# A change to a kernel

A Trainium2 kernel in raw Bass. Each change is traced through the code before it is run; then its result is given, and at the end why.

## The inputs

From the reference program:

~~~python
D_MODEL = 2048
BATCH = 1
SEQ = 256
DEPTH = 2
GRID_W = 64
CTX_LEN = 256
D_MLSTM = D_MODEL // 2
N_MLSTM_HEADS = 4
MLSTM_HEAD_DIM = D_MLSTM // N_MLSTM_HEADS
MLSTM_CHUNK = 64
QK_CONV = 3
N_DIR = 2
D_POOL = D_MODEL - D_MLSTM
POOL_WINDOWS = (2, 4, 8, 16)
N_POOL_GROUPS = len(POOL_WINDOWS)
POOL_GROUP_DIM = D_POOL // N_POOL_GROUPS
N_GATE = 2 * N_DIR * N_MLSTM_HEADS
N_IN_EVEN = 5 * D_MLSTM + N_GATE + 2 * D_POOL
EVEN_SPLITS = (D_MLSTM, 2 * D_MLSTM, 3 * D_MLSTM, 4 * D_MLSTM, 5 * D_MLSTM,
               5 * D_MLSTM + N_GATE, 5 * D_MLSTM + N_GATE + D_POOL)
D_SGU = D_MODEL
N_SGU_HEADS = 8
SGU_HEAD_DIM = D_SGU // N_SGU_HEADS
SGU_CHUNK = 128
N_IN_ODD = 3 * D_SGU
N_EVEN = (DEPTH + 1) // 2
N_ODD = DEPTH // 2
DEEPNORM_ALPHA = (2.0 * DEPTH) ** 0.25
DEEPNORM_BETA = (8.0 * DEPTH) ** -0.25
LN_EPS = 1e-5
DEPTH_2 = 1
N_MEM = 256
RET_HEADS = 8
RET_QK_DIM = 128
RET_V_DIM = 256
D_RET_QK = RET_HEADS * RET_QK_DIM
D_RET_V = RET_HEADS * RET_V_DIM
def setup_inputs(seed=0):
    out = dict(first_inputs(seed))
    for name, value in second_inputs(seed + 1).items():
        if name != "x":
            out[name + "_2"] = value
    return out
def setup_inputs(seed=0):
    import zlib
    import numpy as np
    out = dict(_drawn_inputs(seed))
    spreads = {}
    factors = {'ctx': 5.785,
     'c_ctx': 3.019,
     'ada_b': 4.972,
     'conv_qk': 4.685,
     'b_igate': 200.0,
     'b_fgate': 2.854,
     'mh_norm_g': 8.0,
     'pool_scale': 8.0,
     'sgu_ln_g': 8.0,
     'sgu_ln_b': 8.0,
     'b_sp': 7.042,
     'norm_mix_w_2': 7.474,
     'ret_gn_w_2': 8.0,
     'rnn_conv_b_2': 8.0,
     'rg_b_a_2': 38.954,
     'rg_b_x_2': 29.124,
     'norm_xa_w_2': 8.0,
     'norm_mem_w_2': 8.0,
     'norm_ffn_w_2': 19.94,
     'ffn_conv_b_2': 39.084,
     'final_norm_w_2': 20.14}
    for name, (base, spread) in spreads.items():
        noise = np.random.default_rng([zlib.crc32(name.encode()), seed]).standard_normal(out[name].shape)
        drawn = base * np.exp(spread * noise) if base else spread * noise
        out[name] = __import__('jax').numpy.asarray(drawn.astype(out[name].dtype))
    for name, factor in factors.items():
        out[name] = (out[name] * factor).astype(out[name].dtype)
    return out
~~~

## The kernel

This version passes the check below. Parts that the changes do not touch are left out, as marked.

~~~python
from contextlib import ExitStack
import numpy as np
import concourse.bass as bass
import concourse.mybir as mybir
F32 = mybir.dt.float32
F32R = mybir.dt.float32r
I32 = mybir.dt.int32
ALU = mybir.AluOpType
ACT = mybir.ActivationFunctionType
AX = mybir.AxisListType.X
P = 128
T = 256
# ... lines 13 to 26 left out
FC = FF // P
# ... lines 28 to 54 left out
class Stage:
    def __init__(self, name, weights, mode, iters, group_units=DC // KU, groups=2, ada=None, gate=False, act=1, dve=0, ready=0, first_unit=0):
# ... lines 57 to 71 left out
        if gate:
            at = self.kinds.index(("w", 0, 3, True)) + 1
            self.kinds[at:at] = [("x", 0, k, k == GATE_UNITS - 1) for k in range(GATE_UNITS)]
# ... lines 75 to 146 left out
for _s in STAGES:
    for _j in MOD_AT.get(_s.name, ()):
        MOD_PLACE[_s.name, _j] = len(MOD_PLACE)
assert len(MOD_PLACE) == 2 * MOD_CHUNKS
MOD_AHEAD = 5
CTX_AT = STAGE["mem_k"].n - 7
MOD_TURN = CTX_AT - 2
LAM_AT = 8
CTX_LOAD_AT = 84
MEM_SQUARE_AT = {2: 0, 5: 1, 8: 2, 11: 3}
MEM_SUM_AT = {7: 0, 10: 1, 13: 2, 15: 3}
MEM_ROOT_AT, MEM_SCALE_AT, MEM_TURN_AT, MEM_TAKE_AT = 16, 17, 22, 27
TURN_KEYS_AT = (6, 8)
CTX_ROWS_AT = 6
EXP_AT = 9
COLUMNS_AT = 11
LATE_KEYS_AT = 2
STATES_AT = 9
assert all(kind[0] == "w" for kind in STAGE["mem_k"].kinds[MOD_TURN - 1:])
KV_GROUP = {"mem_k": 0, "mem_va": 4, "mem_vb": 5}
MEM_AT = [12 + 2 * q for q in range(8)]
LN_AT = 3
# ... lines 169 to 177 stand in the diff
for _place, _n in MOD_PLACE.items():
    MOD_ISSUE.setdefault(_order[_order.index(_place) + MOD_AHEAD], []).append(_n)
SECTIONS = [
    ("cond", 0, 2, 2), ("mem_pair", 0, 4, 0), ("mem_norm", 2, 5, 1), ("mod", 1, 0, 1),
    ("ctx_gates", 3, 4, 3), ("first_keys", 0, 0, 4), ("lat_exp", 0, 1, 2), ("states", 8, 8, 4), ("lat_gates", 1, 1, 2),
    ("mlstm", 24, 16, 24), ("mh_norm", 2, 3, 2), ("pool", 4, 4, 0), ("ln0", 1, 1, 1), ("sgu_pair", 0, 8, 8),
    ("sgu_mix", 5, 2, 6), ("angles", 0, 1, 2), ("lam", 0, 1, 1), ("ln1", 1, 1, 1), ("mix_norm", 1, 5, 8), ("mix_pair", 0, 8, 8), ("retention", 20, 13, 10),
    ("rglru", 16, 36, 16), ("xa_norm", 1, 1, 0), ("attention", 12, 12, 8),
    ("ffn_norm", 1, 1, 0), ("final", 1, 1, 4),
]
BEFORE, AFTER = {}, {}
_c = dict(pe=0, act=0, dve=0)
for _name, *_n in SECTIONS:
    BEFORE[_name] = dict(_c)
    _c = {k: _c[k] + n for k, n in zip(("pe", "act", "dve"), _n)}
    AFTER[_name] = dict(_c)
SCORES_AT = 13
MASKED_AT = 15
class MlstmStep:
    scores = staticmethod(lambda r: r + 1 if r < 2 else 3 * r - 1)
    products = staticmethod(lambda r: 3 * r + 3 if r < 7 else 23)
    results = staticmethod(lambda r: 3 * r + 4 if r < 7 else 24)
# ... lines 200 to 209 left out
HEAD_STEP = {at: h for h, at in enumerate(HEAD_AT)}
# ... lines 211 to 222 left out
class Steps:
    def __init__(self, eng, own, sems):
        self.eng, self.own, self.sems, self.at, self.n = eng, own, sems, 0, 0
    def wait(self, **need):
        for k, n in need.items():
            self.eng.wait_ge(self.sems[k], BEFORE[SECTIONS[self.at][0]][k] + n)
    def done(self, instruction):
        instruction.then_inc(self.sems[self.own], 1)
        self.n += 1
    def end(self, name):
        assert SECTIONS[self.at][0] == name, (name, SECTIONS[self.at])
        before, after = BEFORE[name][self.own], AFTER[name][self.own]
        assert self.n == after - before, (name, self.own, self.n, after - before)
        self.n = 0
        self.at += 1
class Count:
    def __init__(self):
        self.v, self.i, self.step = 0, None, 0
    def add(self, n=1):
        self.v += n
        return self.at()
    def at(self):
        return self.v if self.i is None else self.i * self.step + self.v
def rounds(eng, n, *counts):
    before = [c.v for c, _ in counts]
# ... lines 248 to 263 left out
def build(nc, t):
    ctx = ExitStack()
    with ctx:
        at = [-(-nc.sbuf_base // 64) * 64]
        def place(name, shape, dt, offset):
            return nc.alloc_sbuf_tensor_at(name, shape, dt, offset=offset)
        def sb(name, shape, dt=F32):
            size = -(-int(np.prod(shape[1:])) * 4 // 32) * 32
            at[0] += size
            return place(name, shape, dt, at[0] - size)
# ... lines 274 to 278 left out
        a_pair_at = at[0]
        a_pair = sb("a_pair", [P, 2, DC, T], F32R)
        a_hi, a_lo = Half(a_pair, 0), Half(a_pair, 1)
        work = at[0]
        at[0] += 88 * 1024
        def wk(name, shape, offset, dt=F32):
            assert offset + int(np.prod(shape[1:])) * 4 <= 88 * 1024, name
            return place(name, shape, dt, work + offset)
# ... lines 287 to 339 left out
        soft = wk("soft", [P, 16], 84 * K)
        h_pair = place("h_pair", [P, 2, FC, T], F32R, a_pair_at)
        f_pair = wk("f_pair", [P, 2, DC, T], 56 * K, F32R)
        f_hi, f_lo = Half(f_pair, 0), Half(f_pair, 1)
        assert a_pair_at + 2 * FC * T * 4 == work + 56 * K
        h_hi, h_lo = Half(h_pair, 0), Half(h_pair, 1)
        y_out = wk("y_out", [P, DC, T], 56 * K)
        cond_wide_at = at[0]
        cond_wide = sb("cond_wide", [P, D])
        mod_raw = sb("mod_raw", [P, MOD_RING, KU * NCOL])
        mod_rows = place("mod_rows", [4, 32 * P], F32, cond_wide_at)
        assert at[0] - cond_wide_at >= 32 * P * 4
        mod_sums = sb("mod_sums", [P, MOD_CHUNKS, 2])
        prm = sb("prm", [P, N_PARAM])
        ident = sb("ident", [P, P])
        ones = sb("ones", [P, P])
        pick = sb("pick", [4, 4, P])
        mod = sb("mod", [P, 96, 2])
        buf_a = sb("buf_a", [P, 4, T])
        buf_b = sb("buf_b", [P, 4, T])
        buf_c = sb("buf_c", [P, 4, T])
        mean = sb("mean", [P, T])
        token_scale = place("token_scale", [P, T], F32, at[0] - T * 4)
        rstd = sb("rstd", [P, T])
        spare = sb("spare", [P, T])
        halves_b = place("halves_b", [P, 2, T], F32, at[0] - 2 * T * 4)
        rg_w = place("rg_w", [P, DC, 2, P], F32, cond_wide_at)
        ratio_last = place("ratio_last", [P, DC // 2, T], F32, cond_wide_at)
        assert (D + MOD_RING * KU * NCOL) * 4 >= DC * 2 * P * 4 and ratio_last.shape[1] * T == DC * P
        stats = sb("stats", [P, 16, 6])
        moments = sb("moments", [P, 16, 2])
        tiny = sb("tiny", [P, 24])
        mem_scale = tiny[:, 22:24]
        lam = sb("lam", [P, 4, 16])
        lam_tmp = sb("lam_tmp", [P, 16])
        both_affine = sb("both_affine", [P, 2, 16])
        assert at[0] <= nc.sbuf_usable_end, (at[0], nc.sbuf_usable_end)
        acc = ctx.enter_context(nc.psum_tensor("acc", [P, 4, NCOL], F32))
        msc = ctx.enter_context(nc.psum_tensor("msc", [P, 4, NCOL], F32))
        def scaled_keys(r):
            return flat(keys_more if r % 4 >= 2 else buf_c)[:, (r % 2) * 2 * MLSTM_D:(r % 2 + 1) * 2 * MLSTM_D]
        def ratio(c, n=1):
            slab = ratio_first if c < DC // 2 else ratio_last
            return slab[:, c % (DC // 2):c % (DC // 2) + n, :].rearrange("p a b -> p (a b)")
        def flat(tile):
            return tile[:].rearrange("p a b -> p (a b)")
        def col(name, c):
            return prm[:, bass.ds(COL[name] + c, 1)]
        def bank(stage, g):
            return 2 * ((stage.g0 + g) % 2)
        def main_part(stage, g):
            return acc[:, bank(stage, g):bank(stage, g) + 2, 0:T]
# ... lines 392 to 410 left out
        pe_step, act_step, dve_step = sem("pe_step"), sem("act_step"), sem("dve_step")
# ... lines 412 to 422 left out
        def loaded(stage, j, i=0):
            place = ring_place(stage, j)
            return raw_landed[place % RING], i * (stage.n // RING * 16) + 16 * (place // RING + 1)
        @block.sync
        def _(sp):
# ... lines 428 to 456 left out
            def load(stage):
                for i in rounds(sp, stage.iters):
                    for j, (kind, g, k, _) in enumerate(stage.kinds):
# ... lines 460 to 484 left out
                        if kind == "w":
                            src, at_ = t[stage.weights], i * stage.n_w + (stage.first_unit + g * stage.group_units + k)
                        else:
                            src, at_ = t["w_gate"], k
                        landed, _ = loaded(stage, j)
                        nc.sync.dma_start(raw[:, ring_place(stage, j) % RING].rearrange("p a b -> p (a b)"),
                                          src[bass.ds(at_, 1), :, :].rearrange("a p n -> p (a n)")).then_inc(landed, 16)
# ... lines 492 to 516 left out
        def _(pe):
# ... lines 518 to 590 left out
            def column_sums(steps_of=(1, 2, 3, 4)):
                for q in range(4):
                    steps.wait(dve=steps_of[q])
                    mm = pe.matmul(msc[:, 0, 0:T], ones[:], buf_b[:, q, :], start=(q == 0), stop=(q == 3))
                steps.done(mm)
            def sums_of(stage, with_mean=False):
                for q in range(4):
                    pe.wait_ge(dve_done, DVE_DONE[stage] - STAGE[stage].dve * STAGE[stage].iters // 4 * (3 - q))
                    if with_mean:
                        pe.matmul(msc[:, 1, 0:T], ones[:], buf_c[:, q, :], start=(q == 0), stop=(q == 3))
                    mm = pe.matmul(msc[:, 0, 0:T], ones[:], buf_b[:, q, :], start=(q == 0), stop=(q == 3))
# ... lines 602 to 695 left out
            for r in range(8):
# ... lines 697 to 710 left out
                for tt in range(2):
                    seen = [j for j in range(2) if (j <= tt if d == 0 else j >= tt)]
                    for j in seen:
                        mm = pe.matmul(acc[:, tt, 0:VA], buf_c[:, first + j, tt * P:(tt + 1) * P], va[:, j, h, :],
# ... lines 715 to 778 left out
                        mm = pe.matmul(msc[:, h // 4, (h % 4) * P:(h % 4 + 1) * P], ones[:], w_sp[:, h, :],
                                       start=(h % 4 == 0), stop=True, skip_group_check=True)
                    steps.done(mm)
            run("sgu_v", b_pair, PAIR["mem_va"], batch=2, side=row_sums)
            def mix(j):
                if j not in MIX_AT:
                    return
                q = MIX_AT.index(j)
                steps.wait(dve=2 + q)
                for c in range(4):
                    for n in range(2):
                        mm = pe.matmul(two_chunks(2, c, n), sgu_tok[:, n, (4 * q + c) * P:(4 * q + c + 1) * P],
                                       w_sp[:, (4 * q + c) // 2, :], start=(c % 2 == 0 and n == 0), stop=True,
                                       skip_group_check=True)
                steps.done(mm)
            run("sgu_u", b_pair, PAIR["sgu"], side=mix)
            steps.end("sgu_mix")
            run("sgu_z", b_pair, PAIR["sgu"])
            run("odd_out", a_pair, PAIR["sgu"], batch=4)
            def second_norm(j):
                if j == LN_AT:
                    steps.end("angles")
                    steps.end("lam")
# ... lines 802 to 808 stand in the diff
            run("ret_q", a_pair, PAIR["mem_vb"], batch=2)
            run("ret_k", a_pair, PAIR["mix"])
            def heads(first):
                def side(j):
                    h = HEAD_STEP.get(first + j)
                    if h is not None:
                        if h == 0:
                            pe.wait_ge(dve_done, DVE_DONE["ret_k"])
                        if h >= 2:
                            steps.wait(dve=1 + h - 2)
                        for k in range(2):
                            mm = pe.matmul(msc[:, h % 2, k * T:(k + 1) * T], kf[:, h, k * P:(k + 1) * P], qf[:, h, :],
                                           start=(k == 0), stop=True, skip_group_check=True)
                        steps.done(mm)
                    h = HEAD_STEP.get(first + j - 2)
                    if h is not None:
                        buf = buf_b if h % 2 == 0 else buf_c
                        pe.wait_ge(act_done, ACT_DONE["ret_k"] + h // 2 + 1)
                        steps.wait(dve=1 + h)
                        if h >= 2:
                            steps.wait(act=1 + h - 2)
                        cols = slice(h * RET_V, (h + 1) * RET_V)
                        out = msc[:, 2 + h % 2, :]
                        pe.matmul(out[:, 0:RET_V], buf[:, 0, 0:P], v_ret[:, 0, cols], start=True, stop=True,
                                  skip_group_check=True)
                        pe.matmul(out[:, RET_V:2 * RET_V], buf[:, 0, P:T], v_ret[:, 0, cols], start=False, stop=False,
                                  skip_group_check=True)
                        steps.done(pe.matmul(out[:, RET_V:2 * RET_V], buf[:, 1, P:T], v_ret[:, 1, cols],
# ... lines 837 to 925 left out
            for h in range(8):
                pe.wait_ge(dve_done, DVE_DONE["ffn_down"] - 2 * (7 - h))
                mm = pe.matmul(msc[:, 0, 0:T], ones[:], (buf_c if h % 2 else buf_b)[:, h // 2, :], start=(h == 0), stop=(h == 7))
            steps.done(mm)
            steps.end("final")
        def raw_of(stage, i, j):
# ... lines 932 to 935 left out
            place = ring_place(stage, j)
            return raw[:, place % RING], raw_landed[place % RING], i * (stage.n // RING * 16) + 16 * (place // RING + 1)
# ... lines 938 to 969 left out
        def _(act):
# ... lines 971 to 979 left out
            def ran(instruction):
                instruction.then_inc(act_done, 1)
                done.add()
# ... lines 983 to 987 left out
            def run(name, group, side=None, by_half=False):
# ... lines 989 to 992 left out
                def finish(i, g, n_used):
                    act.wait_ge(unit_used, n_used)
                    act.wait_ge(acc_free, i * stage.groups + (stage.g0 + g + 2))
                    if stage.mode == "T":
                        if dve.v:
                            act.wait_ge(dve_done, dve.at())
# ... lines 999 to 1006 left out
            both = flat(buf_a)
            def on_buffer(func, scale=1.0):
                def group(i, g):
                    nc.scalar.activation(both, both, func, scale=scale)
                    act.drain()
                    ran(act.nop())
                return group
            def on_slab(slab, func, scale=1.0):
                def group(i, g):
                    part_ = flat(slab)[:, bass.ds(i * (8 * T) + g * (4 * T), 4 * T)]
                    ran(nc.scalar.activation(part_, part_, func, scale=scale))
                return group
            def to_tokens(name, slab):
                def group(i, g):
                    first = bank(STAGE[name], g)
                    nc.scalar.copy(slab[:, :, bass.ds(i * (2 * NCOL) + g * NCOL, NCOL)],
                                   acc[:, first:first + 2, :]).then_inc(acc_free, 1)
                    act.drain()
                    ran(act.nop())
                return group
            def to_pair(hi, chunk=0, scale=1.0, func=None):
                def group(i, g):
                    if func:
                        on_buffer(func)(i, g)
                    def rest():
                        act.wait_ge(dve_done, dve.add())
                        ran(nc.scalar.activation(flat(hi)[:, bass.ds(chunk * T + i * (8 * T) + g * (4 * T), 4 * T)],
                                                 flat(buf_b), ACT.Copy, scale=scale))
# ... lines 1035 to 1051 left out
            def high_part(hi, q, name, after=None):
# ... lines 1053 to 1055 left out
                steps.done(nc.scalar.copy(hi[:, 2 * q:2 * q + 2, :], buf_a[:, 2 * (q % 2):2 * (q % 2) + 2, :]))
# ... lines 1057 to 1094 left out
            def store_keys(i, g):
# ... lines 1096 to 1098 left out
                ran(act.nop())
            def store_values(name):
                def group(i, g):
# ... lines 1102 to 1111 left out
                    ran(act.nop())
# ... lines 1113 to 1120 left out
            def conv_silu(dst, last_later=False):
                def group(i, g):
# ... lines 1123 to 1126 left out
                    def rest():
                        act.wait_ge(dve_done, dve.add())
                        ran(nc.scalar.activation(dst[:, 4 * g:4 * g + 4, :].rearrange("p a b -> p (a b)"), flat(buf_b),
# ... lines 1130 to 1132 left out
            def values(i, g):
# ... lines 1134 to 1138 left out
                ran(act.nop())
# ... lines 1140 to 1145 left out
            def last_keys(name):
                act.wait_ge(dve_done, DVE_DONE[name])
                nc.scalar.activation(kf[:, 4:8, :].rearrange("p a b -> p (a b)"), flat(buf_b), ACT.Silu).then_inc(act_done, 1)
# ... lines 1149 to 1216 left out
            nc.scalar.activation(qf[:, 4:8, :].rearrange("p a b -> p (a b)"), flat(buf_b), ACT.Silu).then_inc(act_done, 1)
# ... lines 1218 to 1223 left out
            def output_gate(i, g):
# ... lines 1225 to 1227 left out
                ran(act.nop())
# ... lines 1229 to 1261 left out
            def modulated(layer):
                def group(i, g):
                    act.wait_ge(mod_ready, 1 + layer)
                    for m in range(4):
                        nc.scalar.activation(buf_a[:, m, :], buf_a[:, m, :], ACT.Copy,
                                             scale=mod[:, bass.ds(i * 8 + (48 * layer + 32 + 4 * g + m), 1), 0])
                    act.drain()
                    ran(act.nop())
                return group
            def with_squares(group):
                def wrapped(i, g):
                    if group:
                        group(i, g)
                    def rest():
                        act.wait_ge(dve_done, dve.add())
                        ran(nc.scalar.activation(both, flat(x)[:, bass.ds(i * (8 * T) + g * (4 * T), 4 * T)], ACT.Square))
# ... lines 1278 to 1307 left out
            run("mem_va", store_values("mem_va"), side=sgu_chunks)
            run("sgu_v", to_tokens("sgu_v", sgu_tok), side=row_sums)
            def deviations(j):
                if j == 2:
                    steps.wait(dve=1)
                    steps.done(nc.scalar.activation(tiny[:, 0:2], moments[:, 0:2, 1], ACT.Sqrt, bias=tiny[:, 20:21]))
            run("sgu_u", with_dve(None), side=deviations)
            steps.end("sgu_mix")
            run("sgu_z", to_pair(a_hi, func=ACT.Silu))
            def second_memory(j):
                mem_again(b_hi, 3, "sgu_z")(j)
                if j == ANGLES_AT + 1:
                    steps.wait(dve=1)
                    nc.scalar.activation(angle[:, 2, :], angle[:, 1, :], ACT.Sin, scale=col("rot_sign", 0))
                    steps.done(nc.scalar.activation(angle[:, 3, :], angle[:, 1, :], ACT.Sin, scale=0.5))
                    steps.end("angles")
                if j == LAM_AT + 1:
                    steps.wait(dve=1)
                    steps.done(nc.scalar.activation(lam[:, 1, :], lam[:, 0, :], ACT.Exp, scale=-1.0))
                    steps.end("lam")
            run("odd_out", with_squares(modulated(1)), side=second_memory)
            def mix_chunks(j):
                if j == LN_AT:
# ... lines 1331 to 1337 stand in the diff
                        mm = nc.scalar.activation(buf[:, m, :], x[:, c, :], ACT.Square, bias=col("post_ln_b", 16 + c),
                                                  scale=col("post_ln_g", 16 + c))
                    steps.done(mm)
                    act.drain()
                    for m in range(4):
                        affine(1, 4 * q + m)
                if j == MIX_SUMS_AT:
                    rms("mix_norm")
                high_part(a_hi, j - MIX_NORM_AT - 1, "mix_pair")
            run("mem_vb", store_values("mem_vb"), side=mix_chunks)
            def halves(slab, g):
                for a in range(2):
                    nc.scalar.copy(both[64 * a:64 * a + 64, :], flat(slab)[64 - 64 * a:128 - 64 * a, g * (4 * T):(g + 1) * (4 * T)])
                act.drain()
                ran(act.nop())
                dve.add()
            run("ret_q", lambda i, g: halves(qf, g))
            run("ret_k", lambda i, g: halves(kf, g))
            def heads(first):
                def side(j):
                    h = HEAD_STEP.get(first + j - 2)
                    if h is not None:
                        steps.wait(pe=2 * h + 2)
# ... lines 1361 to 1386 left out
            def rg_gates(first):
                def side(j):
# ... lines 1389 to 1396 left out
                    nc.scalar.activation(buf_b[:, c % 2, :], msc[:, c % 2, 0:T], ACT.Tanh, bias=lam[:, 1, c:c + 1], scale=0.5)
                    steps.done(nc.scalar.activation(buf_b[:, 2 + c % 2, :], msc[:, c % 2, T:2 * T], ACT.Tanh,
                                                    bias=lam[:, 2, c:c + 1], scale=0.5))
                    act.drain()
                    nc.scalar.activation(buf_c[:, c % 2, :], buf_b[:, c % 2, :], ACT.Tanh, bias=lam[:, 0, c:c + 1],
                                         scale=lam[:, 0, c:c + 1])
                    steps.done(nc.scalar.activation(rec_a[:, c, :], buf_b[:, c % 2, :], ACT.Exp, bias=lam[:, 3, c:c + 1],
# ... lines 1404 to 1413 left out
            def scaled_and_squares(hi, weight):
                def group(i, g):
                    def rest():
# ... lines 1417 to 1419 left out
                        ran(mm)
                        if g % 2:
                            ran(nc.scalar.activation(both, flat(x)[:, (g - 1) * (2 * T):(g + 1) * (2 * T)], ACT.Square))
# ... lines 1423 to 1453 left out
            def gate_and_value(first, i, g):
                half = g % 2
                dst = buf_b if g < 2 else buf_c
                act.wait_ge(dve_done, dve.add())
                for m in range(2 * half, 2 * half + 2):
                    at_ = FC * (g // 2) + 4 * first + m
                    mm = nc.scalar.activation(dst[:, m, :], buf_a[:, m, :], ACT.Identity, bias=prm[:, bass.ds(i * 4 + (COL["ffn_conv_b"] + at_), 1)],
                                              scale=prm[:, bass.ds(i * 4 + (COL["ffn_conv_w"] + 4 * FC + at_), 1)])
                ran(mm)
                def rest():
                    act.wait_ge(dve_done, dve.add())
                    part = flat(dst)[:, half * (2 * T):(half + 1) * (2 * T)]
                    if g < 2:
                        ran(nc.scalar.activation(part, part, ACT.Silu))
                    else:
                        ran(nc.scalar.copy(flat(h_hi)[:, bass.ds(i * (4 * T) + (first * (4 * T) + half * (2 * T)), 2 * T)], part))
# ... lines 1470 to 1472 left out
            def squares_and_weighted(i, g):
                def rest():
# ... lines 1475 to 1477 left out
                    ran(nc.scalar.activation(both[:, part], flat(x)[:, first * T:(first + 2) * T], ACT.Square))
# ... lines 1479 to 1482 left out
            def weighted(first):
                for c in range(first, first + 2):
                    mm = nc.scalar.activation(y_out[:, c, :], x[:, c, :], ACT.Copy, scale=col("final_norm", c))
                ran(mm)
# ... lines 1487 to 1517 left out
        def _(dve):
# ... lines 1519 to 1545 left out
            def ran(instruction):
                instruction.then_inc(dve_done, 1)
                done.add()
# ... lines 1549 to 1562 left out
            def run(name, group, between=None, side=None, dest=None, scale=None, by_half=False):
                stage = STAGE[name]
                def finish(i, g, n_used):
# ... lines 1566 to 1573 left out
                    out = dest(i, g) if dest else buf_a[:, 2 * (g % 2):2 * (g % 2) + 2, :]
# ... lines 1575 to 1577 left out
                    def whole():
                        dve.drain()
                        if scale:
                            mm = vec.tensor_tensor(out, out, bcast(scale, 2), ALU.mult)
                            if g % 2 or by_half:
                                ran(mm)
# ... lines 1584 to 1599 left out
            def in_slab(slab):
                return lambda i, g: slab[:, bass.ds(i * 8 + 2 * g, 2), :]
            def finished(i, g):
                ran(dve.drain())
# ... lines 1604 to 1617 left out
            def pair_step(hi, lo, make, q, name, before=None):
                if 2 <= q < 10:
                    p = q - 2
                    steps.wait(act=p + 1)
                    vec.tensor_tensor(lo[:, 2 * p:2 * p + 2, :], buf_a[:, 2 * (p % 2):2 * (p % 2) + 2, :],
                                      hi[:, 2 * p:2 * p + 2, :].bitcast(F32), ALU.subtract).then_inc(pair_ready, 1)
                if 0 <= q < 8:
# ... lines 1625 to 1627 left out
                    for c in range(2):
                        mm = make(buf_a[:, 2 * (q % 2) + c, :], 2 * q + c)
# ... lines 1630 to 1670 left out
            def low(hi, lo, q):
                vec.tensor_tensor(lo[:, 2 * q:2 * q + 2, :], buf_a[:, 2 * (q % 2):2 * (q % 2) + 2, :],
# ... lines 1673 to 1735 left out
            def modulated(q, slab, which, n):
                for c in range(2 * q, 2 * q + 2):
                    vec.tensor_scalar(buf_a[:, 2 * (q % 2) + c % 2, :], slab[:, c, :], mod[:, 16 + c, which:which + 1],
# ... lines 1739 to 1749 left out
            def conv3(first):
                def weight(tap, m):
                    return col("conv_qk", 16 * tap + first + m)
                for m in range(4):
                    vec.tensor_scalar(buf_b[:, m, :], buf_a[:, m, :], weight(1, m), None, ALU.mult)
                dve.drain()
                for m in range(4):
                    vec.scalar_tensor_tensor(buf_b[:, m, 1:T], buf_a[:, m, 0:T - 1], weight(0, m), buf_b[:, m, 1:T],
                                             ALU.mult, ALU.add)
                dve.drain()
                for m in range(4):
                    mm = vec.scalar_tensor_tensor(buf_b[:, m, 0:T - 1], buf_a[:, m, 1:T], weight(2, m),
                                                  buf_b[:, m, 0:T - 1], ALU.mult, ALU.add)
                return mm
            def conv_qk(first):
                def group(i, g):
                    if act_at.v:
                        dve.wait_ge(act_done, act_at.at())
                    ran(conv3(first + 4 * g))
# ... lines 1769 to 1777 left out
            def ctx_rows():
                dve.wait_ge(gate_rows, 1)
                decays()
                vec.tensor_reduce(small[:, 0:2], rows[:, 4:6, :], AX, ALU.max)
# ... lines 1782 to 1850 left out
            def weighted(r):
                steps.wait(act=MlstmStep.exps(r))
                first = 2 * (r % 2)
                steps.done(vec.scalar_tensor_tensor(buf_c[:, first:first + 2, :].rearrange("p a b -> p (a b)"),
# ... lines 1855 to 1895 left out
            def output_gate(i, g):
                wait_act()
                part = h_tok[:, :, g * NCOL:(g + 1) * NCOL]
                ran(vec.scalar_tensor_tensor(part, buf_a[:].rearrange("p (a b) t -> p a (b t)", a=2), 1.0, part,
# ... lines 1900 to 1913 left out
                    dve.drain()
                    for n in range(8):
                        part = h_tok[:, n // 4, (n % 4) * MLSTM_D:(n % 4 + 1) * MLSTM_D]
                        mm = vec.tensor_scalar(part, part, moments[:, n, 0:1], tiny[:, 8 + n:9 + n], ALU.subtract, ALU.mult)
                    steps.done(mm)
            run("pool_u", none(), side=normalise_mlstm)
            steps.end("mh_norm")
            def gate_to_pair(factor, hi, lo, chunk=0):
                def group(i, g):
                    wait_act()
                    at_ = i * (8 * T) + g * (4 * T)
                    ran(vec.tensor_tensor(flat(buf_b), flat(buf_a), flat(factor)[:, bass.ds(at_, 4 * T)], ALU.mult))
                    def rest():
                        wait_act()
                        at_ = chunk * T + i * (8 * T) + g * (4 * T)
                        vec.tensor_tensor(flat(lo)[:, bass.ds(at_, 4 * T)], flat(buf_b),
                                          flat(hi)[:, bass.ds(at_, 4 * T)].bitcast(F32),
                                          ALU.subtract).then_inc(pair_ready, 1)
                    return rest
                return group
            dve.wait_ge(act_step, AFTER["mh_norm"]["act"])
            run("mlstm_z", gate_to_pair(h_feat, b_hi, b_lo))
# ... lines 1936 to 1941 stand in the diff
                        wait_act()
                    part = flat(x)[:, bass.ds(i * (8 * T) + g * (4 * T), 4 * T)]
                    ran(vec.scalar_tensor_tensor(part, part, scale, flat(buf_a), ALU.mult, ALU.add))
                    def rest():
# ... lines 1946 to 1956 stand in the diff
                steps.wait(pe=1)
                vec.tensor_scalar(mean[:], msc[:, 1, 0:T], 1.0 / D, None, ALU.mult)
                dve.drain()
                vec.tensor_tensor(rstd[:], mean[:], mean[:], ALU.mult)
                dve.drain()
                steps.done(vec.scalar_tensor_tensor(spare[:], msc[:, 0, 0:T], 1.0 / D, rstd[:], ALU.mult, ALU.subtract))
                steps.wait(act=1)
                vec.reciprocal(rstd[:], rstd[:])
                steps.end(name)
            def normalised(c, n):
                part = x[:, c:c + n, :]
                vec.tensor_tensor(part, part, bcast(mean, n), ALU.subtract)
                dve.drain()
                mm = vec.tensor_tensor(part, part, bcast(rstd, n), ALU.mult)
                dve.drain()
                return mm
            def mem_again(hi, lo, n, j):
                if j - 1 not in MEM_AT:
                    return
                q = MEM_AT.index(j - 1)
                dve.wait_ge(chunks_high, 8 * n + q + 1)
                for c in range(2 * q, 2 * q + 2):
# ... lines 1979 to 2010 left out
            def normalise_and_mix(j):
# ... lines 2012 to 2029 left out
                if j in MIX_AT:
                    q = MIX_AT.index(j)
                    for c in range(4):
                        h = (4 * q + c) // 2
                        vec.scalar_tensor_tensor(buf_c[:, c, 0:P], row_sum[:, h, :], col("sgu_ln_b", 4 * q + c),
# ... lines 2035 to 2037 left out
                    for c in range(4):
                        mm = vec.scalar_tensor_tensor(
                            sgu_s[:, 4 * q + c, :].rearrange("p (n t) -> p n t", n=2),
                            msc[:, 2 + c // 2, (c % 2) * T:(c % 2 + 1) * T].rearrange("p (n t) -> p n t", n=2),
                            col("sgu_ln_g", 4 * q + c), buf_c[:, c, 0:P].unsqueeze(1).to_broadcast([P, 2, P]),
# ... lines 2043 to 2045 left out
            def times_slab(i, g):
                part = flat(sgu_s)[:, bass.ds(i * (8 * T) + g * (4 * T), 4 * T)]
                ran(vec.tensor_tensor(part, part, flat(buf_a), ALU.mult))
# ... lines 2049 to 2065 left out
                    dve.drain()
                for part in TWO_PI_PARTS:
                    vec.scalar_tensor_tensor(ang, pos, -part, ang, ALU.mult, ALU.add)
                    dve.drain()
                steps.done(vec.tensor_scalar(ang, ang, PI_BELOW, -PI_BELOW, ALU.min, ALU.max))
            def make_cos():
                steps.wait(act=1)
                vec.tensor_tensor(cos, angle[:, 3, :], angle[:, 3, :], ALU.mult)
                dve.drain()
                steps.done(vec.tensor_scalar(cos, cos, -2.0, 1.0, ALU.mult, ALU.add))
                dve.drain()
                steps.end("angles")
            def second_memory(j):
                mem_again(b_hi, b_lo, 3, j)
                if j == ANGLES_AT:
                    make_angles()
                if j == ANGLES_AT + 2:
                    make_cos()
                if j == LAM_AT:
                    set_lam(0)
                if j == LAM_AT + 2:
                    set_lam(1)
            run("odd_out", residual(ALPHA, with_mean=True), side=second_memory)
# ... lines 2089 to 2095 stand in the diff
                    dve.drain()
                if j in QUARTERS_AT:
                    quarter_sums(QUARTERS_AT[j])
                if j in NORMALISE_AT:
                    steps.done(normalised(4 * NORMALISE_AT[j], 4))
                if j == MIX_NORM_AT:
                    reciprocal_of_root(5)
                    steps.end("mix_norm")
                pair_step(a_hi, a_lo, rms_of(x, "norm_mix"), j - MIX_NORM_AT, "mix_pair")
            run("mem_vb", none(), side=mix_chunks)
            def rotated(slab):
                def group(i, g):
                    wait_act()
                    part = slab[:, 4 * g:4 * g + 4, :]
                    vec.tensor_tensor(part, part, cos.unsqueeze(1).to_broadcast([P, 4, T]), ALU.mult)
                    vec.tensor_tensor(buf_b[:], buf_a[:], sin.unsqueeze(1).to_broadcast([P, 4, T]), ALU.mult)
                    dve.drain()
                    ran(vec.tensor_tensor(part, part, buf_b[:], ALU.add))
                return group
            run("ret_q", rotated(qf), dest=in_slab(qf))
            run("ret_k", rotated(kf), dest=in_slab(kf))
            def heads(first):
                def side(j):
                    h = HEAD_STEP.get(first + j)
                    if h is not None:
                        if h == 0:
                            dve.wait_ge(ret_in, 32)
                        buf = buf_b if h % 2 == 0 else buf_c
                        steps.wait(pe=2 * h + 1)
                        vec.scalar_tensor_tensor(buf[:, 0, :], msc[:, h % 2, 0:T], RET_QK ** -0.5, decay[:, h, :],
                                                 ALU.mult, ALU.mult)
                        steps.done(vec.scalar_tensor_tensor(buf[:, 1, P:T], msc[:, h % 2, T + P:2 * T], RET_QK ** -0.5,
# ... lines 2128 to 2154 left out
            def conv4(i, g):
                def weight(tap, m):
                    return prm[:, bass.ds(i * 8 + (COL["rnn_conv_w"] + 16 * tap + 4 * g + m), 1)]
                def part(m, start):
                    return flat(xr)[:, bass.ds(i * (8 * T) + ((4 * g + m) * T + start), T - start)]
                for m in range(4):
                    vec.tensor_scalar(part(m, 0), buf_a[:, m, :], weight(3, m),
                                      prm[:, bass.ds(i * 8 + (COL["rnn_conv_b"] + 4 * g + m), 1)], ALU.mult, ALU.add)
                for shift in (1, 2, 3):
                    dve.drain()
                    for m in range(4):
                        mm = vec.scalar_tensor_tensor(part(m, shift), buf_a[:, m, 0:T - shift], weight(3 - shift, m),
                                                      part(m, shift), ALU.mult, ALU.add)
                ran(mm)
# ... lines 2169 to 2173 left out
            def merge_first(i, g):
                wait_act()
                part = flat(merged)[:, bass.ds(i * (8 * T) + g * (4 * T), 4 * T)]
                ran(vec.scalar_tensor_tensor(part, flat(buf_a), 1.0, part, ALU.add, ALU.mult))
            def rg_chunk(c):
                steps.wait(act=rg_act_step(c, 2))
                vec.scalar_tensor_tensor(xr[:, c, :], buf_b[:, 2 + c % 2, :], 1.0, xr[:, c, :], ALU.add, ALU.mult)
                vec.tensor_scalar(buf_c[:, 2, :], buf_c[:, c % 2, :], 1.0, None, ALU.add)
                dve.drain()
                vec.reciprocal(buf_c[:, 3, :], buf_c[:, 2, :])
                dve.drain()
                steps.done(vec.tensor_tensor(ratio(c), buf_c[:, c % 2, :], buf_c[:, 3, :], ALU.mult))
# ... lines 2186 to 2209 left out
            def merge_second(i, g):
                at_ = i * (8 * T) + g * (4 * T)
                vec.scalar_tensor_tensor(flat(buf_b), flat(sig_b)[:, bass.ds(at_, 4 * T)], 1.0, flat(buf_a), ALU.add, ALU.mult)
                dve.drain()
                ran(vec.tensor_tensor(flat(buf_b), flat(buf_b), flat(merged)[:, bass.ds(at_, 4 * T)], ALU.add))
                def rest():
                    wait_act()
                    vec.scalar_tensor_tensor(flat(a_lo)[:, bass.ds(at_, 4 * T)], flat(buf_b), 0.5,
                                             flat(a_hi)[:, bass.ds(at_, 4 * T)].bitcast(F32), ALU.mult,
                                             ALU.subtract).then_inc(pair_ready, 1)
                return rest
            run("rnn_proj", merge_second)
            def residual_and_low(hi, lo, weight):
                def group(i, g):
                    part = flat(x)[:, g * (2 * T):(g + 1) * (2 * T)]
                    ran(vec.tensor_tensor(part, part, flat(buf_a)[:, g % 2 * (2 * T):(g % 2 + 1) * (2 * T)], ALU.add))
                    def rest():
                        dve.drain()
                        wait_act()
                        for c in range(2 * g, 2 * g + 2):
                            mm = vec.scalar_tensor_tensor(lo[:, c, :], x[:, c, :], col(weight, c), hi[:, c, :].bitcast(F32),
                                                          ALU.mult, ALU.subtract)
# ... lines 2232 to 2238 stand in the diff
            def attention(first):
                def side(j):
                    h, step = head_at(first + j)
                    if step == 0:
                        steps.wait(pe=3 * h + 1)
                        vec.tensor_reduce(soft[:, 0:2], msc[:, 0, :].rearrange("p (a b) -> p a b", a=2), AX, ALU.max)
                        dve.drain()
                        steps.done(vec.tensor_scalar(soft[:, 2:4], soft[:, 0:2], -(XA_D ** -0.5), None, ALU.mult))
                        steps.wait(act=3 * h + 1)
                        vec.reciprocal(soft[:, 6:8], soft[:, 4:6])
                        dve.drain()
                        for tt in range(2):
                            mm = vec.tensor_scalar(prob[:, tt, :], prob[:, tt, :], soft[:, 6 + tt:7 + tt], None, ALU.mult)
                        steps.done(mm)
                    if step == 2:
                        steps.wait(act=3 * h + 3)
                        vec.tensor_tensor(a_lo[:, 4 * h:4 * h + 4, :].rearrange("p a b -> p (a b)"),
                                          msc[:, 2:4, :].rearrange("p a b -> p (a b)"),
                                          a_hi[:, 4 * h:4 * h + 4, :].bitcast(F32).rearrange("p a b -> p (a b)"),
                                          ALU.subtract).then_inc(pair_ready, 1)
                        if h == XA_H - 1:
                            steps.end("attention")
# ... lines 2261 to 2264 left out
            def gate_and_value(first, i, g):
                half = g % 2
                wait_act()
                dst = buf_b if g < 2 else buf_c
                for shift in (1, 2):
                    if shift == 2:
                        dve.drain()
                    for m in range(2 * half, 2 * half + 2):
                        at_ = 2 * FC * (2 - shift) + FC * (g // 2) + 4 * first + m
                        vec.scalar_tensor_tensor(dst[:, m, shift:T], buf_a[:, m, 0:T - shift],
                                                 prm[:, bass.ds(i * 4 + (COL["ffn_conv_w"] + at_), 1)],
                                                 dst[:, m, shift:T], ALU.mult, ALU.add)
                dve.drain()
                part = slice(half * (2 * T), (half + 1) * (2 * T))
                if g < 2:
                    ran(dve.drain())
                    return wait_act
                ran(vec.tensor_tensor(flat(buf_c)[:, part], flat(buf_c)[:, part], flat(buf_b)[:, part], ALU.mult))
                def rest():
                    wait_act()
                    at_ = i * (4 * T) + (first * (4 * T) + half * (2 * T))
                    low = vec.tensor_tensor(flat(h_lo)[:, bass.ds(at_, 2 * T)], flat(buf_c)[:, part],
                                            flat(h_hi)[:, bass.ds(at_, 2 * T)].bitcast(F32), ALU.subtract)
                    if half:
                        low.then_inc(pair_ready, 1)
                return rest
            run("ffn_first", lambda i, g: gate_and_value(0, i, g), side=token_reciprocal("ffn_norm"), scale=token_scale,
                by_half=True)
            run("ffn_up", lambda i, g: gate_and_value(1, i, g), scale=token_scale, by_half=True)
            def residual_by_half(i, g):
                first = 8 * i + 2 * g
                part = flat(x)[:, first * T:(first + 2) * T]
                half = slice(g % 2 * (2 * T), (g % 2 + 1) * (2 * T))
                ran(vec.tensor_tensor(part, part, flat(buf_a)[:, half], ALU.add))
# ... lines 2299 to 2306 stand in the diff
            reciprocal_of_root(1)
            dve.wait_ge(act_done, ACT_DONE["ffn_down"])
            for q in range(4):
                part = y_out[:, 4 * q:4 * q + 4, :]
                steps.done(vec.tensor_tensor(part, part, bcast(rstd, 4), ALU.mult))
            steps.end("final")
def units(w):
    k, n = w.shape
    w = w.reshape(k // (KU * P), KU, P, n // NCOL, NCOL).transpose(3, 0, 2, 1, 4)
    return np.ascontiguousarray(w).reshape(-1, P, UNIT)
def laid(name, w):
    return (units_f if MODE_OF[name] == "F" else units)(w)
def units_f(w):
    k, n = w.shape
    w = w.reshape(k // (2 * KU * P), 2 * KU, P, 2 * n // NCOL, NCOL // 2).transpose(3, 0, 2, 1, 4)
    return np.ascontiguousarray(w).reshape(-1, P, UNIT)
def chunks(a):
    return np.ascontiguousarray(a.reshape(a.shape[0], -1, P).transpose(2, 1, 0))
def columns_of(v):
    return v.reshape(-1, P).T
def spread_heads(a):
    out = np.zeros((a.shape[0], 4, 32), a.dtype)
    out[:, :, :4] = a.reshape(a.shape[0], 4, 4)
# ... lines 2330 to 2348 left out
    half = RET_QK // 2
# ... lines 2350 to 2392 left out
    for name, first in (("w_sgu_u", 0), ("w_sgu_v", D), ("w_sgu_z", 2 * D)):
# ... lines 2394 to 2398 left out
    first = 0
# ... lines 2400 to 2426 left out
~~~

## The check

Each version is built for the chip and then run in the instruction-level simulator with its race detector on. The run must end, and the outputs must be finite and agree with the reference within bounds. A version can fail by a data race, a semaphore race, a deadlock, NaN or inf, wrong values, a read of memory that it has not written, or a refusal by the build. The simulator fills memory that was never written with NaN and refuses most reads of bytes that still belong to an earlier tile.

## Change 1, to the kernel above

~~~diff
--- before.py
+++ after.py
@@ -169,9 +169,9 @@
 ROW_SUM_AT = 20
 MIX_SUMS_AT = 13
 MIX_NORM_AT = 14
-NORMALISE_AT = {4: 0, 5: 1, 7: 2, 9: 3}
-SQUARES_AT = {5: 0, 6: 1, 8: 2, 10: 3}
-QUARTERS_AT = {6: 0, 8: 1, 10: 2, 11: 3}
+NORMALISE_AT = {4: 0, 5: 1, 7: 2, 8: 3}
+SQUARES_AT = {5: 0, 6: 1, 8: 2, 9: 3}
+QUARTERS_AT = {6: 0, 7: 1, 9: 2, 10: 3}
 ANGLES_AT = 4
 MOD_ISSUE = {}
 _order = [(_s.name, _j) for _s in STAGES for _j in range(_s.n if _s.iters == 1 else 0)]
@@ -802,7 +802,7 @@
                     sums_of("odd_out", with_mean=True)
                     steps.end("ln1")
                 if j == MIX_SUMS_AT:
-                    column_sums((3, 5, 7, 8))
+                    column_sums((3, 4, 7, 8))
                     steps.end("mix_norm")
                     steps.end("mix_pair")
             run("mem_vb", b_pair, PAIR["mem_vb"], side=second_norm)
@@ -1331,7 +1331,7 @@
                     layer_norm("ln1")
                 q = SQUARES_AT.get(j)
                 if q is not None:
-                    steps.wait(dve=(1, 2, 4, 6)[q])
+                    steps.wait(dve=(1, 2, 5, 6)[q])
                     buf = buf_a if q % 2 == 0 else buf_c
                     for m in range(4):
                         c = 4 * q + m
@@ -1936,6 +1936,10 @@
             steps.end("pool")
             dve.wait_ge(act_step, AFTER["pool"]["act"])
             run("pool_z", gate_to_pair(pool_y, b_hi, b_lo, chunk=8))
+            def four_sums(out, four, two):
+                vec.tensor_tensor(two, four[:, 0:2, :], four[:, 2:4, :], ALU.add)
+                dve.drain()
+                return vec.tensor_tensor(out, two[:, 0, :], two[:, 1, :], ALU.add)
             def residual(scale, with_mean=False):
                 def group(i, g):
                     if with_mean:
@@ -1946,11 +1950,13 @@
                         at_ = i * (2 * T) + g * T
                         if with_mean:
                             dve.drain()
-                            vec.tensor_reduce(flat(buf_c)[:, bass.ds(at_, T)], part.rearrange("p (c t) -> p t c", t=T), AX,
-                                              ALU.add)
+                            four, out = part.rearrange("p (c t) -> p c t", t=T), flat(buf_c)[:, bass.ds(at_, T)]
+                            vec.tensor_tensor(out, four[:, 0, :], four[:, 1, :], ALU.add)
+                            for c in (2, 3):
+                                dve.drain()
+                                vec.tensor_tensor(out, out, four[:, c, :], ALU.add)
                         wait_act()
-                        ran(vec.tensor_reduce(flat(buf_b)[:, bass.ds(at_, T)], buf_a[:].rearrange("p c t -> p t c"), AX,
-                                              ALU.add))
+                        ran(four_sums(flat(buf_b)[:, bass.ds(at_, T)], buf_a[:], buf_a[:, 0:2, :]))
                     return rest
                 return group
             def layer_norm(name):
@@ -2089,7 +2095,7 @@
             def quarter_sums(q):
                 steps.wait(act=q + 1)
                 buf = buf_a if q % 2 == 0 else buf_c
-                steps.done(vec.tensor_reduce(buf_b[:, q, :], buf[:].rearrange("p c t -> p t c"), AX, ALU.add))
+                steps.done(four_sums(buf_b[:, q, :], buf[:], buf[:, 0:2, :]))
             def mix_chunks(j):
                 if j == LN_AT:
                     layer_norm("ln1")
@@ -2232,7 +2238,7 @@
                         mm.then_inc(pair_ready, 1)
                         if g % 2:
                             wait_act()
-                            ran(vec.tensor_reduce(buf_b[:, g // 2, :], buf_a[:].rearrange("p c t -> p t c"), AX, ALU.add))
+                            ran(four_sums(buf_b[:, g // 2, :], buf_a[:], buf_a[:, 0:2, :]))
                     return rest
                 return group
             run("mix_out", residual_and_low(b_hi, b_lo, "norm_xa"), by_half=True)
@@ -2299,8 +2305,8 @@
                 def rest():
                     wait_act()
                     sums = buf_c if g % 2 else buf_b
-                    ran(vec.tensor_reduce(sums[:, first // 4, :], flat(buf_a)[:, half].rearrange("p (c t) -> p t c", t=T), AX,
-                                          ALU.add))
+                    two = flat(buf_a)[:, half]
+                    ran(vec.tensor_tensor(sums[:, first // 4, :], two[:, 0:T], two[:, T:2 * T], ALU.add))
                     act_at.add()
                 return rest
             run("ffn_down", residual_by_half, by_half=True)
~~~

### Trace

1. Hunks in order.
   - Constants: `NORMALISE_AT` moves quarter 3 from j=9 to 8. `SQUARES_AT` moves quarter 3 from 10 to 9. `QUARTERS_AT` moves quarters 1, 2, 3 from 8, 10, 11 to 7, 9, 10.
   - PE: `column_sums((3, 5, 7, 8))` becomes `(3, 4, 7, 8)`, a wait on `dve_step` before reads of `buf_b`.
   - ACT: the square waits become `(1, 2, 5, 6)`, guarding `x`, `buf_a`, `buf_c`.
   - DVE: new helper `four_sums(out, four, two)`, which writes `two` and then `out`.
   - `residual`: the mean sum into `buf_c` becomes three adds; the square sum into `buf_b` uses `four_sums` with `buf_a[:, 0:2, :]` as scratch.
   - `quarter_sums`: `four_sums` with scratch in `buf_a` or `buf_c`.
   - `residual_and_low`: `four_sums` into `buf_b[:, g // 2, :]`.
   - `residual_by_half`: one add of two T-wide halves of `buf_a`.

2. Recount of the `mix_norm` DVE steps. In `mix_chunks` the quarter sum stands before the normalise at the same j.
   - Old: j4 N0=1, j5 N1=2, j6 Q0=3, j7 N2=4, j8 Q1=5, j9 N3=6, j10 Q2=7, j11 Q3=8. This matches the old constants (1,2,4,6) and (3,5,7,8).
   - New: j4 N0=1, j5 N1=2, j6 Q0=3, j7 Q1=4 then N2=5, j8 N3=6, j9 Q2=7, j10 Q3=8.
   - The total is 8, as `("mix_norm", 1, 5, 8)` asks, so the assert in `end` holds. Squares need N0..N3 = 1,2,5,6, and the column sums need Q0..Q3 = 3,4,7,8. Both edited tuples match.

3. Do the moved squares overwrite a buffer still being summed? Square 2 writes `buf_a`, last used by Q0 (step 3), and waits for 5. Square 3 writes `buf_c`, last used by Q1 (step 4), and waits for 6. Each step is incremented by the second add of `four_sums`, which follows the drain after the scratch write. Both the scratch write and the last read are therefore covered by the count.

4. Could the tighter schedule close a cycle?
   - DVE Q1 at j7 waits act 2, from square 1 at ACT j6, which waits dve 2 from DVE j5.
   - ACT square 2 at j8 waits dve 5, from DVE j7.
   - DVE Q2 at j9 waits act 3, from ACT j8.
   - ACT square 3 at j9 waits dve 6, from DVE j8.
   - DVE Q3 at j10 waits act 4, from ACT j9.

   Every cross wait points one j back. Old Q0 (j6 on ACT j5) and old square 2 (ACT j8 on DVE j7) had the same distance, so the per-unit coupling sees no shorter lead than one it already carried. The bodies of the unit loops are left out, but none of these waits points to the same or a later j. No cycle shows.

5. The x accesses in that section. N3 at j8 writes `x[:, 12:16, :]`. ACT at j8 squares and applies its affine to chunks 8..11, and earlier chunks before that. The ranges are disjoint. Square 3 at j9 waits for step 6, attached to the last multiply in `normalised`, so chunks 12..15 are complete. `column_sums` at PE j13 and the norm at j14 still follow Q3 at j10.

6. `four_sums` itself. The first add reads `four[:, 0:2, :]` and `four[:, 2:4, :]`, each [P,2,T], and writes `two`, the same bytes as its first input. Is an in-place two-source add hazardous? The overlap is exact, so each element is read before its own result is written. The Trainium skill's VectorE page gives `tensor_tensor` no 2-port mode, so the split-half overlap problem does not arise. The second add reads what the first wrote. That page warns that the automatic DRAIN does not make a same-engine read-after-write safe. Here an explicit `dve.drain()` stands between them, the construct this raw code uses for that purpose. The dependency closes. Both second-add inputs are [P,T], and so is `out`. Everything is fp32 SBUF starting at partition 0, so two SBUF inputs lie in one quadrant.

7. `residual` with mean. `dve.drain()` follows the x update. Then `out` = chunk 0 + chunk 1, and for c = 2 and 3 a drain and an add of chunk c. Four chunks are summed once each: the same total as the old reduce over c. Is the last add into `buf_c` left without a signal? It has no increment, as the old reduce had none. After it come `wait_act()`, the first add of `four_sums`, a drain, and only then the add inside `ran(...)`. PE in `sums_of` waits `dve_done` before reading `buf_c`, and that increment lies behind the drain. Ordered.
   Offsets: with i=0, g=0, 1, 2 and 3 give 0, T, 2T and 3T. These are quarters 0..3 of `buf_b` and `buf_c`, as before. `rearrange("p (c t) -> p c t", t=T)` on a 4T-wide part gives [P,4,T]. With a register-held i, indexing only adds c*T elements to the offset.

8. The new destructive write to `buf_a` in `residual`. Does anyone still need those squares, or the residual input that stood there first? The input was consumed by `ran(vec.scalar_tensor_tensor(part, part, scale, flat(buf_a), ...))`. ACT then waits `dve_done` in `with_squares` and overwrites `both`. DVE runs `wait_act()` before `four_sums`. The squares' only printed reader is this sum. The increment is on the final read, behind the scratch write's drain. The number of `ran` calls is unchanged, so `DVE_DONE` and the waits of `sums_of` stay valid.

9. `residual_and_low`, by halves. At odd g ACT writes all of `both` from `flat(x)[:, (g - 1) * (2 * T):(g + 1) * (2 * T)]`. DVE waits for it, then sums. g=1 gives `buf_b[:, 0]`, a middle g=5 gives `buf_b[:, 2]`, the last g=7 gives `buf_b[:, 3]`. The low part reads x, `hi` and the weight, not `buf_a`. Group g+1 refills `buf_a[:, 0:2]`, exactly the scratch. The old reduce read those bytes until the same `ran`; the scratch write is drained before it. If DVE does the refill itself, only a write after a read remains, which needs a wait or an explicit drain between the two. The finish lines are left out, but the access adds no later end point.

10. `residual_by_half`. `half` is 2T wide, and T columns plus the next T columns replace a two-element reduce. No scratch is written and no drain is needed between new instructions. For g=0 and g=1 the output is `buf_b[:, 0]` and `buf_c[:, 0]`; for i=1, g=3, first=14 gives `buf_c[:, 3]`. The final PE loop's `h // 2` agrees.

11. End of `mix_chunks`. Q2 scratch in `buf_a` at j9 precedes `pair_step` at j14, which rewrites `buf_a`. Q3 scratch in `buf_c` at j10 precedes `rotated`, which takes `buf_a` and `buf_b`. `four_sums` is defined earlier in the same DVE function than all its uses. No memory is allocated and PSUM use is unchanged. Summation order changes only by fp32 rounding.

12. Weighing. The riskiest new access is the in-place scratch write to `buf_a` and `buf_c`. It closes by the `dve.drain()` in `four_sums`, with the increment on the second add and ACT waits of 5 and 6 against sums at 3 and 4. The renumbering is consistent on all three engines. What remains is a hidden use of `buf_a` in the left-out finish code, or an operand-form refusal; neither is indicated. A pass is forecast.

Verdict before the run: it passes the check (chance of passing: 92 in 100).

### Result

The version passed the check. It also gave the right result on a Trainium2 chip.

## Why change 1 passed

A near version failed with a data race:

~~~text
RaceCondition: Single-core race (core 0)
READ(x_52) without proper synchronization with prior op WRITE(x_52) which is DVE instruction #1147, but this READ is only synchronized with DVE instructions through #1146.
Prior Instruction I-24245 : DVE TensorTensor out=[dt.float32@x_52_set+2048:[[4096, 128], [1, 1024]]] in=[dt.float32@x_52_set+2048:[[4096, 128], [1, 1024]], dt.float32@mean_118_set:[[256, 128], [0, 4], [1, 256]]] op=AluOpType.subtract 
[cut]
~~~

From that version to this one:

~~~diff
--- before.py
+++ after.py
@@ -364,5 +364,4 @@
         spare = sb("spare", [P, T])
         halves_b = place("halves_b", [P, 2, T], F32, at[0] - 2 * T * 4)
-        two_sums = place("two_sums", [P, 2, T], F32, at[0] - 4 * T * 4)
         rg_w = place("rg_w", [P, DC, 2, P], F32, cond_wide_at)
         ratio_last = place("ratio_last", [P, DC // 2, T], F32, cond_wide_at)
@@ -804,5 +803,5 @@
                     steps.end("ln1")
                 if j == MIX_SUMS_AT:
-                    column_sums((3, 5, 7, 8))
+                    column_sums((3, 4, 7, 8))
                     steps.end("mix_norm")
                     steps.end("mix_pair")
@@ -1333,5 +1332,5 @@
                 q = SQUARES_AT.get(j)
                 if q is not None:
-                    steps.wait(dve=(1, 2, 4, 6)[q])
+                    steps.wait(dve=(1, 2, 5, 6)[q])
                     buf = buf_a if q % 2 == 0 else buf_c
                     for m in range(4):
@@ -1952,5 +1951,9 @@
                         if with_mean:
                             dve.drain()
-                            four_sums(flat(buf_c)[:, bass.ds(at_, T)], part.rearrange("p (c t) -> p c t", t=T), two_sums[:])
+                            four, out = part.rearrange("p (c t) -> p c t", t=T), flat(buf_c)[:, bass.ds(at_, T)]
+                            vec.tensor_tensor(out, four[:, 0, :], four[:, 1, :], ALU.add)
+                            for c in (2, 3):
+                                dve.drain()
+                                vec.tensor_tensor(out, out, four[:, c, :], ALU.add)
                         wait_act()
                         ran(four_sums(flat(buf_b)[:, bass.ds(at_, T)], buf_a[:], buf_a[:, 0:2, :]))
~~~

The easiest place to break was the count that ACT waits on before squaring quarter 2 of `x`. The new tables put Q1 at j=7, ahead of N2 in `mix_chunks`. The DVE steps become N0=1, N1=2, Q0=3, Q1=4, N2=5, N3=6, Q2=7, Q3=8. In the old order N2 was step 4.

The line that keeps it right is `steps.wait(dve=(1, 2, 5, 6)[q])`, which ties square 2 to the increment on N2's final multiply.

The near version kept `(1, 2, 4, 6)`, so its square 2 could start after Q1. Its message names a DVE subtract of `mean` on `x` at element 2048, 1024 elements long. With T=256 that is chunks 8 to 11, quarter 2, the first half of `normalised` for N2. The read was ordered only through #1146, one instruction before the write #1147. This fits a wait on step 4. The reader's id is cut; it is likely ACT's `Square` of `x[:, c, :]` with q=2.

The rule comes from the code and the message: a wait on a cumulative count must reach at least the producer's position in the new order. The passing version ran correctly on the chip; no chip run of the near version is shown.

The trace in hindsight. The forecast was right. Step 2 decided it: it recounted all eight DVE steps and matched "Squares need N0..N3 = 1,2,5,6", the count whose stale value raced in the near version. Step 5 adds the range argument for `x`, though it spells out only square 3's wait. Step 4 left the unit loop bodies open and step 9 the left-out finish lines. The simulator pass settles for the simulator that neither deadlocks nor races, and the right result on the chip shows no wrong values in that run. The hidden use of `buf_a` doubted in step 12 did not appear.

To carry over. When steps that share one cumulative semaphore are reordered, recount every consumer's wait from the new program order, including places where two producers fall in the same loop slot and swap.
